# A change to a kernel

A Trainium2 kernel in raw Bass. Each change is traced through the code before it is run; then its result is given, and at the end why.

## The inputs

From the reference program:

~~~python
D_MODEL = 1024
BATCH = 1
SEQ = 1024
DEPTH = 2
CHUNK = 64
Q_BLOCK = 128
RMS_EPS = 1e-6
ROPE_BASE = 10000.0
RET_HEADS = 8
RET_QK_DIM = D_MODEL // RET_HEADS
RET_V_DIM = 2 * RET_QK_DIM
RET_QK_WIDTH = RET_HEADS * RET_QK_DIM
RET_WIDTH = RET_HEADS * RET_V_DIM
RET_IN = 2 * RET_QK_WIDTH + 2 * RET_WIDTH
MLA_HEADS = 8
MLA_NOPE = 128
MLA_ROPE = 64
MLA_V = 128
MLA_WIDTH = MLA_HEADS * MLA_V
Q_LORA = 384
KV_LORA = 256
MLA_IN = Q_LORA + MLA_WIDTH
DEPTH_2 = 1
N_MIXERS = 2
D_FF = 4 * D_MODEL
EPS = 1e-6
GLA_HEADS = 4
GLA_DK = D_MODEL // 2
GLA_DV = D_MODEL
GLA_HEAD_K = GLA_DK // GLA_HEADS
GLA_HEAD_V = GLA_DV // GLA_HEADS
GLA_GATE_RANK = 16
GLA_GATE_NORM = 16.0
GLA_CHUNK = 64
GLA_IN = 2 * GLA_DK + 2 * GLA_DV + GLA_GATE_RANK
FOX_HEADS = 16
FOX_HEAD_DIM = D_MODEL // FOX_HEADS
FOX_BLOCK = 128
FOX_IN = 3 * D_MODEL + FOX_HEADS + D_MODEL
_drawn_inputs = setup_inputs
def setup_inputs(seed=0):
    out = dict(first_inputs(seed))
    for name, value in second_inputs(seed + 1).items():
        if name != "x":
            out[name + "_2"] = value
    return out
def setup_inputs(seed=0):
    import zlib
    import numpy as np
    out = dict(_drawn_inputs(seed))
    spreads = {}
    factors = {'g_kv': 3.085,
     'g_kv_lat': 2.745,
     'g_pre_b': 2.803,
     'g_q_lat': 4.146,
     'g_post_b': 4.077,
     'l0_b_gk_2': 3.667,
     'l0_g_onorm_2': 9.0,
     'l0_norm_ffn_2': 3.868}
    for name, (base, spread) in spreads.items():
        noise = np.random.default_rng([zlib.crc32(name.encode()), seed]).standard_normal(out[name].shape)
        drawn = base * np.exp(spread * noise) if base else spread * noise
        out[name] = __import__('jax').numpy.asarray(drawn.astype(out[name].dtype))
    for name, factor in factors.items():
        out[name] = (out[name] * factor).astype(out[name].dtype)
    return out
~~~

## The kernel

This version passes the check below. Parts that the changes do not touch are left out, as marked.

~~~python
import math
import collections
import functools
import itertools
from contextlib import ExitStack
import concourse.bass as bass
import numpy as np
from concourse import mybir
F32 = mybir.dt.float32
F32R = mybir.dt.float32r
BF16 = mybir.dt.bfloat16
U32 = mybir.dt.uint32
# ... lines 13 to 16 left out
P = 128
SEQ = 1024
# ... lines 19 to 25 left out
RV = 2 * RQK
RET_CHUNK = 64
RET_W = RET_HEADS * RV
MLA_HEADS = 8
NOPE, MROPE, MV = 128, 64, 128
Q_LORA, KV_LORA = 384, 256
GLA_HEADS = 4
GK = 128
GV = 256
GRANK = 16
# ... lines 36 to 100 left out
def retention_and_latents(nc, place, x, x_cols, gain_in, w_wide, w_narrow, gated, w, gain, g_post, x_next, g_kv, g_pre, w_lat, w_gate, g_lat,
# ... lines 102 to 106 left out
    KB = 1024
    with ExitStack() as ctx:
# ... lines 109 to 144 left out
        oS = place("ra_oS", [P, 2, RV], F32, 195 * KB + 512)
# ... lines 146 to 164 left out
        WIDES, NARROWS = KT, KT // 2
        PIECES = WIDES + NARROWS
# ... lines 167 to 203 left out
        with ExitStack() as first:
            def early_bank(name):
                return first.enter_context(nc.psum_tensor("ra_" + name, [P, HALF], F32))
            qkv_ps = [early_bank("qkv_ps0"), early_bank("qkv_ps1")]
            gate_ps, g_first, qkT_ps, s_ps, o_ps, k_ps = (
# ... lines 209 to 242 left out
        (wh_done, wl_done, gT_mm, gh_done, gl_done, y_mm, sy_done, my_done, ry_done, scaled, y_done, w_free) = (
            sem("wa_" + n) for n in ("wh_done wl_done gT_mm gh_done gl_done y_mm sy_done my_done ry_done scaled y_done "
                                     "w_free").split())
# ... lines 246 to 624 left out
        def _(act):
# ... lines 626 to 632 left out
            def square_y(t, slot, stored):
# ... lines 634 to 636 left out
                act.activation(y[:, slot, :], y_ps[slot][:, :, :].rearrange("p a n -> p (a n)"), ACT.Square,
                               accum_out=sy[:, slot:slot + 1]).then_inc(sy_done, 1)
            def square_x(t):
# ... lines 640 to 646 left out
                act.activation(x_ps[:, :, :].rearrange("p a n -> p (a n)"), staging[:, t % 2, :], ACT.Square,
                               accum_out=ss[:, t:t + 1]).then_inc(ss_done, 1)
# ... lines 649 to 769 left out
        def _(pool):
# ... lines 771 to 787 left out
            def rotate_key(t):
                H = MROPE // 2
# ... lines 790 to 796 left out
                pool.tensor_tensor(ktmp[:, H:], kr[:, 0:H], s, ALU.mult).then_inc(kr_part, 1)
                pool.wait_ge(kr_part, 2 * t + 1)
                pool.tensor_tensor(krot[:, 0, 0:H], krot[:, 0, 0:H], ktmp[:, 0:H], ALU.subtract)
                pool.tensor_tensor(krot[:, 0, H:], krot[:, 0, H:], ktmp[:, H:], ALU.add).then_inc(kr_part, 1)
# ... lines 801 to 816 left out
        def _(dve):
# ... lines 818 to 837 left out
            def norm_and_gate(s, pair, odd, t):
# ... lines 839 to 843 left out
                dve.tensor_tensor(gated_tile(odd, t), oS[:, t % 2, :], gated_tile(odd, t), ALU.mult).then_inc(G_done, 1)
# ... lines 845 to 859 left out
            def moments(s, t):
                dve.wait_ge(o_copied, s + 1)
                dve.bn_stats(bn[:, :], oS[:, t % 2, :]).then_inc(bn_part, 1)
# ... lines 863 to 883 left out
            def values_lower(s, t):
                dve.wait_ge(vh_done, s + 1)
                dve.scalar_tensor_tensor(vl[:, t % 2, :], qkv_ps[t % 2][:, 2 * RQK:QKV], xrms[:, 1, t:t + 1],
                                         vh[:, t % 2, :].bitcast(F32), ALU.mult, ALU.subtract).then_inc(vl_done, 1)
# ... lines 888 to 967 left out
        def _(dve):
            def g_lower(t, slot):
                for q in range(NQ):
                    dve.wait_ge(gh_done, t * NQ + q + 1)
                    dve.tensor_tensor(gl[:, slot, 4 * q:4 * q + 4, :], g_ps[q][:, :].rearrange("p (k n) -> p k n", k=4),
                                      gh[:, slot, 4 * q:4 * q + 4, :].bitcast(F32), ALU.subtract).then_inc(gl_done, 1)
# ... lines 974 to 1051 left out
        def _(pe):
            def project(out, t, weights, at, rows, first_at=None):
                hi, lo = weights
                for kt in rows:
                    if first_at is not None:
                        pe.wait_ge(inl_done, first_at + kt + 1)
                    for i, (a, b) in enumerate(((tokl, hi), (tokh, lo), (tokh, hi))):
                        last = pe.matmul(out, a[:, kt, t * P:(t + 1) * P], b[:, kt, at:at + HALF],
                                         start=(kt == 0 and i == 0), stop=(kt == KT - 1 and i == 2))
                return last
# ... lines 1062 to 1073 left out
            def attend(s, h, t, older):
                pe.wait_ge(sT_done, s + 1)
                pe.wait_ge(vl_done, s + 1)
                if older:
                    pe.wait_ge(o_copied, s)
# ... lines 1079 to 1092 left out
            def step(s, h, t, weights, older, pair=None, between=lambda: None, middle=lambda: None):
                if older >= 2:
                    pe.wait_ge(vl_done, s - 1)
# ... lines 1096 to 1100 left out
                project(out, t, weights, 0, range(KT // 2, KT), as_they_come).then_inc(qkv_mm, 1)
# ... lines 1102 to 1106 left out
                if pair is not None:
                    if older:
                        pe.wait_ge(silu_done, NT * pair + t)
                    project(gate_ps[:, :], t, weights, QKV, range(KT), None if older else KT).then_inc(gate_mm, 1)
# ... lines 1111 to 1124 left out
            def odd_head(pair):
                h = 2 * pair + 1
                pe.wait_ge(inl_done, splits(pair, PIECES - 1))
# ... lines 1128 to 1138 left out
            pe.wait_ge(inl_done, splits(pair, PIECES - 1))
# ... lines 1140 to 1142 left out
            pe.wait_ge(vl_done, LAST)
# ... lines 1144 to 1157 left out
        def _(pe):
# ... lines 1159 to 1185 left out
            def project(t):
                pe.wait_ge(xl_done, 2 * t + 2)
                if t == 1:
                    pe.wait_ge(y_done, NT - 1)
                if t >= 2:
                    pe.wait_ge(lat_done, t - 1)
                for kt in range(KT):
                    if t == 0:
                        pe.wait_ge(ll_done, kt + 1)
                    for out, a, b in ((kv_ps[t % 2][:, 0:KVW], 0, KVW), (cq_ps[t % 2][:, 0:Q_LORA], KVW, WL)):
                        for i, (xx, ww) in enumerate(((xl, lh), (xh, ll), (xh, lh))):
                            last = pe.matmul(out, xx[kt // 4][:, kt % 4, t * P:(t + 1) * P], ww[:, kt, a:b],
                                             start=(kt == 0 and i == 0), stop=(kt == KT - 1 and i == 2))
                last.then_inc(lat_mm, 1)
# ... lines 1200 to 1279 left out
def attention(place, sems, banks, kv, cq, spare, gains, w_head, silu_gate, con, ident, staging, gated):
# ... lines 1281 to 1284 left out
    H = MLA_HEADS
    KB = 1024
# ... lines 1287 to 1320 left out
    s_ps, T_ps, j_ps, v_ps = banks
    rope_in, w_in, raw_gained = sem("rope_in"), sem("w_in"), sem("raw_gained")
# ... lines 1323 to 1326 left out
    (mask_done, wh_done, wl_done, vh_done, vl_done, rh_done, rl_done, j_mm, jh_done, jl_done, s_mm, max_done,
     exp_done, inv_done, prob_done, T_mm, Th_done, Tl_done, v_mm, g_done) = (
        sem(n) for n in ("mask_done wh_done wl_done vh_done vl_done rh_done rl_done j_mm jh_done jl_done s_mm max_done "
# ... lines 1330 to 1336 left out
        return TG * h + groups(i)[-1][0]
    def before(h, i, n):
# ... lines 1339 to 1346 stand in the diff
            head(2 * pair + 1, 1, False, 2)
            head(2 * pair + 2, 0, False, 2)
        head(H - 3, 1, False, 2)
        head(H - 2, 0, False, 1)
        head(H - 1, 1, False, 0)
    def sync(sp, meanwhile):
# ... lines 1353 to 1360 left out
        def load_rotary(h, u):
            if type(h) is not int or h:
# ... lines 1363 to 1367 left out
        def head(h, u, first, behind):
# ... lines 1369 to 1374 left out
            if not first:
                store(h - 1, 1 - u)
                if behind:
                    sp.wait_ge(g_out[1 - u], 8 * (h + 1 - (1 - u)))
            if behind:
                load_gate(h + 1, 1 - u)
            else:
                meanwhile(sp, False)
# ... lines 1383 to 1390 left out
    def scalar(act, meanwhile):
        def w_upper(h, part, first=False):
# ... lines 1393 to 1399 stand in the diff
        def v_upper(h, slot):
            wait_alone(act)
            act.activation(vh[:, slot, :, :], v[:, :, ds(h * MV, MV)], ACT.Copy).then_inc(vh_done, 1)
        def r_upper(h, half):
            act.wait_ge(twice_in, 32 * h + 32)
# ... lines 1405 to 1411 stand in the diff
        def transposed_upper(h, i):
            for g, k0, nk in groups(i):
                act.wait_ge(T_mm, TG * h + g + 1)
                if g == groups(i)[0][0] and (i > 1 or type(h) is not int or h):
# ... lines 1416 to 1418 left out
        def exponential(h, i, older):
# ... lines 1420 to 1423 left out
            act.activation(prob[:, i % 2, 0:w], s_ps[i % 2][:, :, :].rearrange("p a n -> p (a n)")[:, 0:w], ACT.Exp,
                           bias=nmax[:, i % 2:i % 2 + 1], accum_out=rsum[:, i % 2:i % 2 + 1]).then_inc(exp_done, 1)
        def head(h, u, first, behind):
            for i in range(NT):
                if i == 1 and not first:
                    transposed_upper(h - 1, NT - 1)
# ... lines 1430 to 1441 stand in the diff
                    meanwhile(act, i)
                    continue
                if i == 1:
                    v_upper(h + 1, 1 - u)
                if i in (2, 4) and behind > 1:
                    w_upper(h + 2, i // 2 - 1)
                if i == 5:
                    r_upper(h + 1, 0)
        def r_copy(t):
# ... lines 1451 to 1453 left out
            act.activation(qr[:, t % 2, :], (j_ps, v_ps)[t % 2][:, :], ACT.Copy, scale=SCALE).then_inc(qr_done, 1)
# ... lines 1455 to 1457 left out
        w_upper(0, 0, True)
        w_upper(0, 1, True)
        for t in range(NT):
# ... lines 1461 to 1463 left out
                r_copy(t + 3)
# ... lines 1465 to 1477 stand in the diff
    def w_lower(dve, h, part):
        dve.wait_ge(wh_done, 2 * h + part + 1)
        for k in ((2, 3, 4), (0, 1))[part]:
            last = dve.scalar_tensor_tensor(wl[:, k, :], raw[:, k, :], gains[:, k:k + 1],
                                            wh[:, k, :].bitcast(F32), ALU.mult, ALU.subtract)
        last.then_inc(wl_done, 1)
    def w_lower_apart(pool, h, part):
        at = slice(*((2, 5), (0, 2))[part])
        n = at.stop - at.start
# ... lines 1487 to 1493 stand in the diff
        eng.tensor_tensor(vl[:, slot, :, :], v[:, :, ds(h * MV, MV)], vh[:, slot, :, :].bitcast(F32),
                          ALU.subtract).then_inc(vl_done, 1)
# ... lines 1496 to 1499 left out
    def gpsimd(pool):
# ... lines 1501 to 1507 left out
        for t in range(NT):
# ... lines 1509 to 1514 left out
            c = cos[:, t:t + 1, :].broadcast_to([P, H, W])
            s = sin[:, t:t + 1, :].broadcast_to([P, H, W])
# ... lines 1517 to 1525 left out
        def head(h, u, first, behind):
            if first:
# ... lines 1528 to 1548 stand in the diff
                                         ALU.mult, ALU.subtract).then_inc(jl_done, 1)
            else:
                dve.tensor_tensor(kl[:, u, at], bank[:, :], kh[:, u, at].bitcast(F32), ALU.subtract).then_inc(jl_done, 1)
# ... lines 1552 to 1570 left out
        def gate(h, j, slot):
# ... lines 1572 to 1574 left out
            at = slice(2 * j * P, (2 * j + 2) * P)
            dve.tensor_tensor(sg[:, slot, at], v_ps[:, 0:2 * P], sg[:, slot, at], ALU.mult).then_inc(g_done, 1)
# ... lines 1577 to 1605 stand in the diff
        gate(H - 1, 3, 1)
        meanwhile(dve, NT + 1)
    def tensor(pe, meanwhile):
# ... lines 1609 to 1612 left out
            return pe.matmul(out, ah, bh, start=False, stop=stop)
        def project(h, g, first=False):
# ... lines 1615 to 1624 stand in the diff
                last = three(project_bank(g, first)[:, :], ((wh[:, k, :], wl[:, k, :]), (sh[:, src, at], sl[:, src, at])),
                             k == ks[0], k == ks[-1])
            last.then_inc(j_mm, 1)
# ... lines 1628 to 1634 stand in the diff
            q = slice(i * P, (i + 1) * P)
            for c in range(i // 4 + 1):
# ... lines 1637 to 1654 left out
        def values(h, j, slot):
            pe.wait_ge(Tl_done, last_group(h, 2 * j + 1) + 1)
            if j == 0:
                pe.wait_ge(vl_done, h + 1)
            else:
                pe.wait_ge(g_done, 4 * h + j)
            for k in range(2 * j + 2):
                a = P if k == 2 * j + 1 else 0
                last = three(v_ps[:, a:2 * P], ((vh[:, slot, k, :], vl[:, slot, k, :]), (pth[:, k, a:], ptl[:, k, a:])),
                             k == 0, k == 2 * j + 1)
            last.then_inc(v_mm, 1)
# ... lines 1666 to 1685 stand in the diff
            for k in range(3):
                last = three((j_ps, v_ps)[t % 2][:, :],
# ... lines 1688 to 1693 left out
        for t in range(NT):
# ... lines 1695 to 1706 left out
                pe.wait_ge(qrT_copied, t - 1)
            for k in range(4):
# ... lines 1709 to 1715 stand in the diff
        pe.wait_ge(qrT_copied, NT)
        heads(pe, head)
        meanwhile(pe, 0)
        transposes(H - 1, NT - 1, 2)
        meanwhile(pe, 1)
        values(H - 1, 3, 1)
    return (Attended(sg[:, (H - 1) % 2, :], j_mm, s_mm, exp_done, v_mm, g_done, g_out, qrT_mm),
# ... lines 1723 to 1745 left out
def gla_heads(place, sems, banks, xT, gain, w_qk, w_vr, w_low, w_up, b_gk, masks, which, ident, neghalf, staging, arrived, gated, wb):
    KB = 1024
# ... lines 1748 to 1759 left out
    vrh = place("gl_vrh", [P, KT, 2 * GV], F32R, 80 * KB)
    vrl = place("gl_vrl", [P, KT, 2 * GV], F32R, 96 * KB)
    LOW = 6 * GRANK
    low_w = place("gl_low_w", [P, KT, LOW], F32R, 124 * KB)
    raw = staging
    raw_low = staging[:, 0, 0:KT * LOW].rearrange("p (k n) -> p k n", k=KT)
    bias = place("gl_bias", [P, GLA_HEADS], F32, 79 * KB + 768)
# ... lines 1767 to 1773 stand in the diff
    b = place("gl_b", [P, SEQ], F32, 128 * KB)
    EXPONENTS = NL * BT * QUERIES + (NL - 1) * HALF + HALF
# ... lines 1776 to 1780 left out
    q = place("gl_q", [P, SEQ], F32, 132 * KB)
    k = place("gl_k", [P, SEQ], F32, 188 * KB)
# ... lines 1783 to 1788 stand in the diff
    R = place("gl_R", [P, GV], F32, 196 * KB)
    ones = place("gl_ones", [P, P], F32, 76 * KB)
    mask = place("gl_mask", [P, P], U32, 76 * KB + 512)
    so = place("gl_so", [P, 8], F32, 79 * KB + 832)
    mo = place("gl_mo", [P, 2], F32, 79 * KB + 864)
    ro = place("gl_ro", [P, 2], F32, 79 * KB + 896)
    j_ps, vr_ps, l_ps, T_ps, o_ps, k_ps = banks
# ... lines 1796 to 1800 left out
    (ones_set, low_w_high, low_w_done, low_mm, low_high_done, low_done, up_high_done, up_done, wh_done, wl_done, z_mm, mn_done, d_done, e_done, ln_done, la_done, b_done, sub_done, exp_done,
     mul_done, qk_mm, qk_copied, vr_mm, silu_done, score_mm, part_done, mask_done, attend_mm, R_done,
     o_copied, sq_done, mo_done, ro_done, G_done) = (sem(n) for n in (
        "ones_set low_w_high low_w_done low_mm low_high_done low_done up_high_done up_done wh_done wl_done z_mm mn_done d_done e_done ln_done la_done b_done sub_done exp_done "
        "mul_done qk_mm qk_copied vr_mm silu_done score_mm part_done mask_done attend_mm R_done "
        "o_copied sq_done mo_done ro_done G_done").split())
    H = GLA_HEADS
    LAST = H * NT
    PIECES = 6
# ... lines 1810 to 1844 left out
    def sync(sp, meanwhile):
        def load_piece(h, i):
            sp.wait_ge(wl_done, PIECES * h + i - 1)
# ... lines 1848 to 1854 left out
        def store(s, h, t):
            sp.wait_ge(G_done, s + 1)
            sp.dma_start(gated[t * P:(t + 1) * P, ds(h * GV, GV)], sr[:, t, :]).then_inc(g_out[t], 16)
# ... lines 1858 to 1899 left out
    def piece_upper(act, h, i):
        up_, _, rows, n = piece_rows(i)
        act.wait_ge(raw_in[i % 2], 16 * (PIECES // 2 * h + i // 2 + 1))
# ... lines 1903 to 1912 left out
    def scalar(act, meanwhile):
        def w_upper(h, i):
            piece_upper(act, h, i)
        def low_copy(half):
            at = slice(half * HALF, (half + 1) * HALF)
            act.wait_ge(low_mm, half + 1)
            act.activation(low_high[:, at], vr_ps[half][0:LOW, :], ACT.Copy).then_inc(low_high_done, 1)
# ... lines 1920 to 1925 left out
        def exponentials(h, c):
            act.wait_ge(sub_done, 2 * h + c + 1)
            act.activation(lv_main[c][:, :], lv_main[c][:, :], ACT.Exp, scale=INV_NORM)
            act.activation(lv_rest[c][:, 1, :], lv_rest[c][:, 1, :], ACT.Exp, scale=INV_NORM)
            act.activation(lv_rest[c][:, 0, :], b[:, c * HALF:(c + 1) * HALF], ACT.Exp, scale=INV_NORM)
            act.activation(last_decay[:, BT * c:BT * (c + 1)],
                           b[:, c * HALF:(c + 1) * HALF].rearrange("p (t n) -> p t n", n=P)[:, :, P - 1],
                           ACT.Exp, scale=INV_NORM).then_inc(exp_done, 1)
        def qk_copy(h, g):
            act.wait_ge(qk_mm, 4 * h + g + 1)
            dst, scale = ((q, GK ** -0.5), (k, 1.0))[g % 2]
            act.activation(dst[:, g // 2 * HALF:(g // 2 + 1) * HALF], j_ps[:, g % 2, :], ACT.Copy,
                           scale=scale).then_inc(qk_copied, 1)
        def evacuate(s, h, t, older):
# ... lines 1940 to 1942 left out
            act.activation(v[:, t % 4, :], vr_ps[t % 2][:, 0:GV], ACT.Copy)
            if older:
                act.wait_ge(g_out[t], 16 * h)
            act.activation(sr[:, t, :], vr_ps[t % 2][:, GV:], ACT.Silu).then_inc(silu_done, 1)
        def output(s, t, older):
            act.wait_ge(attend_mm, s + 1)
            if older or t >= 2:
# ... lines 1950 to 1956 stand in the diff
                evacuate(s, h, t, older)
                if older or t >= 3:
                    _, tt = before(h, t, 3)
                    output(s - 3, tt, older if t >= 3 else older)
                if more and t < 2:
# ... lines 1962 to 1979 stand in the diff
        for half in range(2):
            wb.split[0](act, half=half)
        log_gates(0, 0)
        act.wait_ge(wb.y_mm, NT)
        w_upper(0, 2)
        w_upper(0, 3)
        qk_copy(0, 1)
        w_upper(0, 4)
        w_upper(0, 5)
        low_copy(1)
        exponentials(0, 0)
        qk_copy(0, 2)
        log_gates(0, 1)
        qk_copy(0, 3)
        heads(act, head)
        for s in range(LAST - 3, LAST):
            output(s, s % NT, 1)
            meanwhile(act, s - LAST + NT + 3)
    def gpsimd_early(pool):
        pool.wait_ge(wb.attended, 4 * MLA_HEADS)
        for part in aT_parts:
            pool.memset(part[:], 0.0)
        pool.memset(ones[:], 1.0).then_inc(ones_set, 1)
    def gpsimd(pool):
        def rms_o(s, t):
            pool.wait_ge(sq_done, s + 1)
# ... lines 2006 to 2020 left out
    def piece_lower(dve, h, i):
        up_, lo_, rows, n = piece_rows(i)
        dve.wait_ge(wh_done, PIECES * h + i + 1)
# ... lines 2024 to 2040 left out
    def vector(dve, meanwhile):
        def w_lower(h, i):
            piece_lower(dve, h, i)
# ... lines 2044 to 2048 left out
        def split_gates(h, only=None):
# ... lines 2050 to 2068 left out
        def exponents(h, c, older):
            dve.wait_ge(b_done, c + 1 if type(h) is int and h == 0 else h + 2)
            if older:
                dve.wait_ge(attend_mm, (h - 1) * NT + BT * c + BT)
            at = slice(c * HALF, (c + 1) * HALF)
            for level, n in enumerate(GLA_BLOCKS):
                if level:
                    src = b[:, at].rearrange("p (g n) -> p g n", n=n)
                    dve.tensor_tensor(keys(c, level).rearrange("p (g n) -> p g n", n=n),
                                      src[:, :, n - 1:n].broadcast_to([P, HALF // n, n]), src, ALU.subtract)
                for r in range(3):
                    src = b[:, at].rearrange("p (t g x) -> p t g x", t=BT, x=4 * n)
                    dve.tensor_tensor(by_reference(c, level, r), behind_reference(b[:, at], level, r),
                                      src[:, :, :, (r + 1) * n - 1:(r + 1) * n].broadcast_to([P, BT, 32 // n, (3 - r) * n]),
                                      ALU.subtract)
            n = GLA_HALF
            src = b[:, at].rearrange("p (t u n) -> p t u n", u=2, n=n)
            dst = halves(c).rearrange("p (t u n) -> p t u n", u=2, n=n)
            mid = src[:, :, 0, n - 1:n].broadcast_to([P, BT, n])
            dve.tensor_tensor(dst[:, :, 0, :], mid, src[:, :, 0, :], ALU.subtract)
            dve.tensor_tensor(dst[:, :, 1, :], src[:, :, 1, :], mid, ALU.subtract)
            src = b[:, at].rearrange("p (t n) -> p t n", n=P)
            dve.tensor_tensor(lv_rest[c][:, 1, :].rearrange("p (t n) -> p t n", n=P),
                              src[:, :, P - 1:P].broadcast_to([P, BT, P]), src, ALU.subtract).then_inc(sub_done, 1)
# ... lines 2093 to 2113 left out
        def carry_state(s, t, older):
            dve.wait_ge(attend_mm, s + 1)
            if t == 0:
                dve.tensor_copy(R[:, :], k_ps[:, 0:GV]).then_inc(R_done, 1)
# ... lines 2118 to 2156 left out
        def head(h, older, more):
            for t in range(NT):
                step(h * NT + t, h, t, older)
                if more and t < 2:
# ... lines 2161 to 2182 stand in the diff
        wb.split[1](dve)
        dve.wait_ge(ones_set, 1)
# ... lines 2185 to 2188 left out
        w_lower(0, 2)
        w_lower(0, 3)
        for slot in range(2):
            dve.wait_ge(wb.x_out[slot], 16 * NT // 2)
        exponents(0, 0, 0)
        low_rest(1)
        w_lower(0, 4)
        w_lower(0, 5)
# ... lines 2197 to 2207 left out
    def tensor(pe, meanwhile):
# ... lines 2209 to 2215 left out
        def project_low(half):
# ... lines 2217 to 2224 left out
            pe.matmul(vr_ps[half][0:LOW, :], low_w[:, KT - 1, :], xh[:, KT - 1, at], start=False, stop=True).then_inc(low_mm, 1)
        def gates(h, only=None):
# ... lines 2227 to 2234 left out
        def project_qk(h, g):
# ... lines 2236 to 2239 left out
            transposed_product(j_ps[:, g % 2, :], qkh, qkl, slice(g % 2 * GK, (g % 2 + 1) * GK), g // 2).then_inc(qk_mm, 1)
        def project_vr(s, h, t, older):
            if t == 0:
                pe.wait_ge(wl_done, PIECES * h + PIECES)
# ... lines 2244 to 2251 left out
            last.then_inc(vr_mm, 1)
        def attend(s, t, older):
# ... lines 2254 to 2260 stand in the diff
                pe.matmul(o_ps[:, 0:GV], lv_rest[c][:, 0, at], R[:, :], start=False, stop=True)
            pe.matmul(k_ps[:, 0:GV], kt_[:, :], v[:, t % 4, :], start=True, stop=True).then_inc(attend_mm, 1)
# ... lines 2263 to 2276 left out
        def head(h, older, more):
            for t in range(NT):
# ... lines 2279 to 2282 left out
                if older or t >= 2:
                    hh, tt = before(h, t, 2)
# ... lines 2285 to 2290 left out
            if more:
                pe.wait_ge(mul_done, 2 * h + 2)
                pe.wait_ge(wl_done, PIECES * h + PIECES + 2)
# ... lines 2294 to 2318 left out
def attention_closing(place, sems, banks, xT, w, x, g_post, ident, neghalf, staging, arrived, x_next, gated, at):
    KB = 1024
# ... lines 2321 to 2376 left out
        for kt in range(3, KW):
# ... lines 2378 to 2391 left out
    def w_upper(act, kt):
        act.wait_ge(raw_in[kt % 2], 16 * (kt // 2 + 1))
        if kt == 0:
            act.wait_ge(at.j_mm, 4 * MLA_HEADS)
        if kt == 5:
            act.wait_ge(at.s_mm, NT * MLA_HEADS)
        act.activation(wh[kt][:, :], staging[:, kt % 2, :], ACT.Copy).then_inc(wh_done, 1)
# ... lines 2399 to 2413 left out
    def square_y(act, t):
        act.wait_ge(y_mm, t + 1)
        act.activation(xl[:, :, t * P:(t + 1) * P], y_ps[t % 2][:, :, :].rearrange("p a (k n) -> p (a k) n", n=P), ACT.Square,
                       accum_out=ss[:, t % 2:t % 2 + 1]).then_inc(ss_done, 1)
    def square_x(act, t):
        act.wait_ge(y_done, t + 1)
        act.activation(xl[:, :, t * P:(t + 1) * P], y[:, t % 2, :].rearrange("p (k n) -> p k n", k=KT), ACT.Square,
                       accum_out=sx[:, t % 2:t % 2 + 1]).then_inc(sx_done, 1)
# ... lines 2422 to 2462 left out
    def w_lower(dve, kt):
        dve.wait_ge(wh_done, kt + 1)
        dve.tensor_tensor(wl[kt][:, :], staging[:, kt % 2, :], wh[kt][:, :].bitcast(F32), ALU.subtract).then_inc(wl_done, 1)
    def g_lower(dve, t, half):
        dve.wait_ge(gh_done, 2 * t + half + 1)
        n = min(4 * half + 4, OWN)
        last = dve.tensor_tensor(glo[t % 2][:, 4 * half:n, :], g_place(t)[:, 4 * half:n, :],
                                 gh[t % 2][:, 4 * half:n, :].bitcast(F32), ALU.subtract)
        if half:
            last = dve.tensor_tensor(glo[t % 2][:, OWN, :], own(t), gh[t % 2][:, OWN, :].bitcast(F32), ALU.subtract)
        last.then_inc(gl_done, 1)
# ... lines 2474 to 2488 left out
    def x_lower(dve, t, half):
        dve.wait_ge(xh_done, 2 * t + half + 1)
        dve.tensor_tensor(xl[:, 4 * half:4 * half + 4, t * P:(t + 1) * P],
# ... lines 2492 to 2506 stand in the diff
    def vector(dve, later):
        for t in range(1, NT):
# ... lines 2509 to 2512 left out
            if t + 1 < NT:
                for half in range(2):
                    g_lower(dve, t + 1, half)
# ... lines 2516 to 2530 left out
    def multiply(pe, t, kt):
# ... lines 2532 to 2542 left out
                                 start=(kt == 0 and i == 0), stop=(kt == KW - 1 and i == 2))
# ... lines 2544 to 2550 stand in the diff
            multiply(pe, 0, kt)
# ... lines 2552 to 2561 left out
def gla_closing(place, sems, banks, xT, w, gain, x, ident, neghalf, staging, arrived, x_next, gated, gl, wb):
    KB = 1024
    KW = w.shape[0] // P
    OWN = GV // P
# ... lines 2566 to 2636 left out
    def w_upper(act, kt):
        act.wait_ge(raw_in[kt % 2], 16 * (kt // 2 + 1))
        if kt == 0:
            act.wait_ge(gl.qk_mm, 4 * GLA_HEADS)
        if kt == 2:
            act.wait_ge(gl.b_done, GLA_HEADS + 1)
        if kt == 3:
            act.wait_ge(gl.mul_done, 2 * GLA_HEADS)
            act.wait_ge(gl.score_mm, GLA_HEADS * NT - 4)
        if kt == 4:
            act.wait_ge(gl.vr_mm, GLA_HEADS * NT)
        act.activation(wh[kt][:, :], staging[:, kt % 2, :], ACT.Copy,
                       scale=gain[:, kt % OWN:kt % OWN + 1]).then_inc(wh_done, 1)
# ... lines 2650 to 2658 left out
    def square_x(act, t):
        act.wait_ge(y_done, t + 1)
        act.activation(xl[:, :, t * P:(t + 1) * P], y[:, t % 2, :].rearrange("p (k n) -> p k n", k=KT), ACT.Square,
                       accum_out=sx[:, t % 2:t % 2 + 1]).then_inc(sx_done, 1)
# ... lines 2663 to 2700 left out
    def w_lower(dve, kt):
        dve.wait_ge(wh_done, kt + 1)
        dve.scalar_tensor_tensor(wl[kt][:, :], staging[:, kt % 2, :], gain[:, kt % OWN:kt % OWN + 1],
                                 wh[kt][:, :].bitcast(F32), ALU.mult, ALU.subtract).then_inc(wl_done, 1)
    def g_lower(dve, t, half):
        dve.wait_ge(gh_done, 2 * t + half + 1)
        dve.tensor_tensor(glo[t % 2][:, 4 * half:4 * half + 4, :], g_ps[half][:, :].rearrange("p (k n) -> p k n", k=4),
                          gh[t % 2][:, 4 * half:4 * half + 4, :].bitcast(F32), ALU.subtract).then_inc(gl_done, 1)
# ... lines 2709 to 2818 left out
def feed_forward(place, sems, banks, x, xT, gain, w1, w2, g_final, neghalf, staging, arrived, out, gl, wc):
    KB = 1024
    NC = D_FF // HALF
    FT = HALF // P
# ... lines 2823 to 2826 left out
    hh = place("ff_hh", [P, FT, SEQ], F32R, 80 * KB)
# ... lines 2828 to 2839 left out
     wl_done, f_mm, relu_done, sq_done, hh_done, hl_done, y_mm, y_added, fin_done) = (
# ... lines 2841 to 2881 left out
    def w_upper(act, c, n):
        act.wait_ge(raw_in[n % 2], 64 * c + 16 * (n // 2) + 16)
        if n < 4:
            for k in range(2):
                kt = 2 * n + k
                last = act.activation(w1h[n][:, k, :], raw[:, n % 2, k * HALF:(k + 1) * HALF], ACT.Copy,
                                      scale=gain[:, kt:kt + 1])
        else:
            last = act.activation(w2h[n - 4][:, :], raw[:, n % 2, :], ACT.Copy)
        last.then_inc(wh_done, 1)
# ... lines 2892 to 2901 left out
    def scalar(act):
        def groups(c, first):
            for j in range(8):
# ... lines 2905 to 2911 left out
                act.wait_ge(sq_done, 8 * c + j + 1)
                act.activation(hh[:, j % 4, j // 4 * HALF:(j // 4 + 1) * HALF], f_ps[j % 2][:, :], ACT.Copy).then_inc(hh_done, 1)
# ... lines 2914 to 2921 left out
        for t in range(NT - 1):
            act.wait_ge(y_added, NT * END + t + 1)
            act.activation(xl[:, :, t * P:(t + 1) * P], acc[t][:, :].rearrange("p (k n) -> p k n", k=KT), ACT.Square,
                           accum_out=ss[:, t:t + 1]).then_inc(ss_done, 1)
        for half in range(2):
            act.wait_ge(y_added, NT * END + NT + half)
            act.activation(xl[:, 4 * half:4 * half + 4, (NT - 1) * P:NT * P],
                           acc[NT - 1][:, half * HALF:(half + 1) * HALF].rearrange("p (k n) -> p k n", k=4), ACT.Square,
                           accum_out=ss[:, NT - 1 + half:NT + half]).then_inc(ss_done, 1)
# ... lines 2931 to 2942 left out
    def w_lower(dve, c, n):
        dve.wait_ge(wh_done, 8 * c + n + 1)
        if n < 4:
            for k in range(2):
                kt = 2 * n + k
                last = dve.scalar_tensor_tensor(w1l[n][:, k, :], raw[:, n % 2, k * HALF:(k + 1) * HALF],
                                                gain[:, kt:kt + 1], w1h[n][:, k, :].bitcast(F32),
                                                ALU.mult, ALU.subtract)
        else:
            last = dve.tensor_tensor(w2l[n - 4][:, :], raw[:, n % 2, :], w2h[n - 4][:, :].bitcast(F32), ALU.subtract)
        last.then_inc(wl_done, 1)
# ... lines 2954 to 2959 left out
    def vector(dve):
        def groups(c, first):
            for j in range(8):
                dve.wait_ge(relu_done, 8 * c + j + 1)
                dve.scalar_tensor_tensor(f_ps[j % 2][:, :], f_ps[j % 2][:, :], 0.0, relu[:, :], ALU.max,
                                         ALU.mult).then_inc(sq_done, 1)
# ... lines 2966 to 3023 left out
        def outer(c, t, first, apart=False):
# ... lines 3025 to 3064 left out
def build(nc, t, out):
# ... lines 3066 to 3075 left out
    with ExitStack() as whole:
# ... lines 3077 to 3085 left out
        def place(name, shape, dt, offset):
            return nc.alloc_sbuf_tensor_at(name, shape, dt, offset=floor + offset)
        KB = 1024
# ... lines 3089 to 3091 left out
        with ExitStack() as opening:
            first = [opening.enter_context(nc.semaphore(n)) for n in (
# ... lines 3094 to 3104 left out
        with ExitStack() as first:
            def bank(name, shape=(P, HALF)):
                return first.enter_context(nc.psum_tensor(name, list(shape), F32))
# ... lines 3108 to 3210 left out
~~~

## The check

Each version is built for the chip and then run in the instruction-level simulator with its race detector on. The run must end, and the outputs must be finite and agree with the reference within bounds. A version can fail by a data race, a semaphore race, a deadlock, NaN or inf, wrong values, a read of memory that it has not written, or a refusal by the build. The simulator fills memory that was never written with NaN and refuses most reads of bytes that still belong to an earlier tile.

## Change 1, to the kernel above

~~~diff
--- before.py
+++ after.py
@@ -1339,8 +1339,17 @@
         return (h, i - n) if i >= n else (h - 1, i - n + NT)
     def projection(g):
         return ((2, 3, 4), (0, 1))[g // 2], ((cqh, cql), (kvh, kvl))[g // 2], g % 2
+    FIRST = (0, 2, 1, 3)
+    def last_head(h):
+        return type(h) is int and h == H - 1
+    def place_of(h, g, first):
+        return FIRST.index(g) if first or last_head(h) else g
     def project_bank(g, first):
-        return v_ps if first and g % 2 else j_ps
+        return v_ps if first and FIRST.index(g) % 2 else j_ps
+    def projected(i, behind):
+        return {2: i < 4, 1: i in (0, 2), 0: i in (0, 1)}[behind]
+    def projection_at(h, i, behind):
+        return (h + 1, i) if behind else (h, 2 * i + 1)
     def heads(eng, head):
         head(0, 0, True, 2)
         with eng.Fori(0, (H - 4) // 2) as pair:
@@ -1393,7 +1402,7 @@
             if part == 0:
                 act.wait_ge(w_in, 16 * h + 16)
             if not first:
-                act.wait_ge(j_mm, 4 * h - 2 + 2 * part)
+                act.wait_ge(j_mm, 3 + part if type(h) is int and h == 1 else 4 * h - 2 + 2 * part)
             for k in ((2, 3, 4), (0, 1))[part]:
                 last = act.activation(wh[:, k, :], raw[:, k, :], ACT.Copy, scale=gains[:, k:k + 1])
             last.then_inc(wh_done, 1)
@@ -1405,7 +1414,7 @@
             at = slice(half * HALF, (half + 1) * HALF)
             act.activation(rh[:, at], twice[:, at], ACT.Copy).then_inc(rh_done, 1)
         def project_upper(h, u, g, first=False):
-            act.wait_ge(j_mm, 4 * h + g + 1)
+            act.wait_ge(j_mm, 4 * h + place_of(h, g, first) + 1)
             dst, scale = ((qh, SCALE), (kh, 1.0))[g // 2]
             act.activation(dst[:, u, g % 2 * HALF:(g % 2 + 1) * HALF], project_bank(g, first)[:, :], ACT.Copy,
                            scale=scale).then_inc(jh_done, 1)
@@ -1430,12 +1439,16 @@
                 if i and i % 2 == 0:
                     transposed_upper(h, i - 1)
                 exponential(h, i, i if first else 2)
-                if i == 1 and behind:
-                    project_upper(h + 1, 1 - u, i)
+                if first and i == 0:
+                    project_upper(0, 0, 3, True)
+                    w_upper(1, 1)
+                hh, g = projection_at(h, i, behind)
+                if i == 1 and projected(i, behind):
+                    project_upper(hh, 1 - u if behind else u, g)
                 if i % 2:
                     transposed_upper(h, i - 1)
-                if i in (0, 2, 3) and behind:
-                    project_upper(h + 1, 1 - u, i)
+                if i != 1 and projected(i, behind):
+                    project_upper(hh, 1 - u if behind else u, g)
                 if i == 0:
                     r_upper(h, 1)
                 if not behind:
@@ -1465,13 +1478,13 @@
             act.wait_ge(qrT_mm, t + 1)
             act.activation(qrT[:, :, t * P:(t + 1) * P], T_ps[t % 2][:, :].rearrange("p (a n) -> p a n", a=4),
                            ACT.Copy).then_inc(qrT_copied, 1)
-        for g in range(4):
-            project_upper(0, 0, g, True)
-        r_upper(0, 0)
-        w_upper(1, 0)
-        w_upper(1, 1)
         act.wait_ge(v_copied, NT)
         v_upper(0, 0)
+        project_upper(0, 0, 0, True)
+        project_upper(0, 0, 2, True)
+        r_upper(0, 0)
+        project_upper(0, 0, 1, True)
+        w_upper(1, 0)
         heads(act, head)
         transposed_upper(H - 1, NT - 1)
         meanwhile(act, NT)
@@ -1487,7 +1500,7 @@
         pool.wait_ge(wh_done, 2 * h + part + 1)
         pool.tensor_tensor(raw[:, at, :], raw[:, at, :], gains[:, at].unsqueeze(2).broadcast_to([P, n, P]), ALU.mult)\
             .then_inc(raw_gained, 1)
-        pool.wait_ge(raw_gained, 2 * h + part - 1)
+        pool.wait_ge(raw_gained, 2 * h + part - 2)
         pool.tensor_tensor(wl[:, at, :], raw[:, at, :], wh[:, at, :].bitcast(F32), ALU.subtract).then_inc(wl_done, 1)
     def v_lower(eng, h, slot):
         eng.wait_ge(vh_done, h + 1)
@@ -1528,21 +1541,19 @@
                 pool.wait_ge(rl_done, 1)
             r_lower(pool, h, 1)
             if behind:
-                if first:
-                    pool.wait_ge(vl_done, 1)
                 v_lower(pool, h + 1, 1 - u)
             for part in range(2):
                 if behind > 1:
                     w_lower_apart(pool, h + 2, part)
             if behind:
                 r_lower(pool, h + 1, 0)
-        pool.wait_ge(wl_done, 2)
-        w_lower_apart(pool, 1, 0)
+        v_lower(pool, 0, 0)
+        pool.wait_ge(wl_done, 3)
         w_lower_apart(pool, 1, 1)
         heads(pool, head)
     def vector(dve, meanwhile):
         def project_lower(h, u, g, first=False):
-            dve.wait_ge(jh_done, 4 * h + g + 1)
+            dve.wait_ge(jh_done, 4 * h + place_of(h, g, first) + 1)
             at, bank = slice(g % 2 * HALF, (g % 2 + 1) * HALF), project_bank(g, first)
             if g < 2:
                 dve.scalar_tensor_tensor(ql[:, u, at], bank[:, :], SCALE, qh[:, u, at].bitcast(F32),
@@ -1577,29 +1588,35 @@
         def head(h, u, first, behind):
             for i in range(NT):
                 maximum(h, i)
+                if not behind and i % 2:
+                    meanwhile(dve, i)
                 if i == 1 and not first:
                     transposed_lower(h - 1, NT - 1)
                 if i and i % 2 == 0:
                     transposed_lower(h, i - 1)
                 normalise(h, i)
-                if i == 1 and behind:
-                    project_lower(h + 1, 1 - u, i)
+                if first and i == 0:
+                    project_lower(0, 0, 3, True)
+                hh, g = projection_at(h, i, behind)
+                if i == 1 and projected(i, behind):
+                    project_lower(hh, 1 - u if behind else u, g)
                 if i == 1 and not first:
                     gate(h - 1, 3, 1 - u)
                 if i >= 3 and i % 2:
                     gate(h, (i - 3) // 2, u)
                 if i % 2:
                     transposed_lower(h, i - 1)
-                if i in (0, 2, 3) and behind:
-                    project_lower(h + 1, 1 - u, i)
-                if not behind:
+                if i != 1 and projected(i, behind):
+                    project_lower(hh, 1 - u if behind else u, g)
+                if not behind and i % 2 == 0:
                     meanwhile(dve, i)
         w_lower(dve, 0, 0)
         w_lower(dve, 0, 1)
-        for g in range(4):
-            project_lower(0, 0, g, True)
+        project_lower(0, 0, 0, True)
+        project_lower(0, 0, 2, True)
         r_lower(dve, 0, 0)
-        v_lower(dve, 0, 0)
+        project_lower(0, 0, 1, True)
+        w_lower(dve, 1, 0)
         heads(dve, head)
         transposed_lower(H - 1, NT - 1)
         meanwhile(dve, NT)
@@ -1615,10 +1632,10 @@
             if g % 2 == 0:
                 pe.wait_ge(wl_done, 2 * h + g // 2 + 1)
             ks, (sh, sl), half = projection(g)
-            if first and g >= 2:
-                pe.wait_ge(jl_done, g - 1)
+            if first and FIRST.index(g) >= 2:
+                pe.wait_ge(jl_done, FIRST.index(g) - 1)
             if not first:
-                pe.wait_ge(jl_done, 4 * h + g)
+                pe.wait_ge(jl_done, 3 if type(h) is int and h == 1 and g == 0 else 4 * h + place_of(h, g, first))
             at = slice(half * HALF, (half + 1) * HALF)
             for k in ks:
                 src = k - 2 if g < 2 else k
@@ -1628,7 +1645,10 @@
         def scores(h, i, u, older):
             if older >= 2:
                 pe.wait_ge(exp_done, NT * h + i - 1)
+            opening = type(h) is int and h == 0
             if i == 0:
+                pe.wait_ge(jl_done, 4 * h + 2 if opening or last_head(h) else 4 * h + 4)
+            if (opening or last_head(h)) and i == 4:
                 pe.wait_ge(jl_done, 4 * h + 4)
             if i % 4 == 0:
                 pe.wait_ge(rl_done, 2 * h + i // 4 + 1)
@@ -1666,20 +1686,23 @@
         def head(h, u, first, behind):
             for i in range(NT):
                 scores(h, i, u, i if first else 2)
-                if i == 0 and behind:
-                    project(h + 1, 0)
+                if first and i == 0:
+                    project(0, 3, True)
+                hh, g = projection_at(h, i, behind)
+                if i == 0 and projected(i, behind):
+                    project(hh, g)
                 if i == 1 and not first:
                     transposes(h - 1, NT - 1, 2)
-                if i == 1 and behind:
-                    project(h + 1, 1)
+                if i == 1 and projected(i, behind):
+                    project(hh, g)
                 if i == 1 and not first:
                     values(h - 1, 3, 1 - u)
                 if i >= 3 and i % 2:
                     values(h, (i - 3) // 2, u)
                 if i:
                     transposes(h, i - 1, i - 1 if first else 2)
-                if 1 < i < 4 and behind:
-                    project(h + 1, i)
+                if i > 1 and projected(i, behind):
+                    project(hh, g)
         def rotary(t):
             if t >= 2:
                 pe.wait_ge(qr_done, t - 1)
@@ -1709,7 +1732,7 @@
                 last = pe.transpose(T_ps[t % 2][:, k * P:(k + 1) * P], rot[:, t % 2, k * P:(k + 1) * P], ident[:])
             last.then_inc(qrT_mm, 1)
         pe.wait_ge(qr_done, NT)
-        for g in range(4):
+        for g in FIRST[:3]:
             project(0, g, True)
         pe.wait_ge(mask_done, 1)
         pe.wait_ge(v_copied, NT)
@@ -1767,7 +1790,7 @@
     up_raw = place("gl_up_raw", [LOW, GK], F32, 79 * KB + 256)
     up_high = place("gl_up_high", [LOW, GK], F32R, 197 * KB)
     up = place("gl_up", [LOW, GK], F32R, 197 * KB + 512)
-    parts = place("gl_parts", [LOW, 2], F32, 198 * KB)
+    parts = place("gl_parts", [LOW, 2], F32, 79 * KB + 928)
     low_high = place("gl_low_high", [LOW, SEQ], F32R, 112 * KB)
     low = place("gl_low", [LOW, SEQ], F32R, 144 * KB)
     mn = place("gl_mn", [P, 2, SEQ], F32, 64 * KB)
@@ -1783,6 +1806,7 @@
     v = place("gl_v", [P, 4, GV], F32, 72 * KB)
     sr = place("gl_sr", [P, NT, GV], F32, 172 * KB)
     oS = place("gl_oS", [P, 2, GV], F32, 192 * KB)
+    osq = place("gl_osq", [P, GV], BF16, 198 * KB)
     aT = place("gl_aT", [P, P], F32, 195 * KB)
     aT_parts = [place("gl_aT_even", [P, P], F32, 78 * KB + 256), place("gl_aT_odd", [P, P], F32, 78 * KB + 768)]
     kt_ = place("gl_kt_", [P, P], F32, 195 * KB + 512)
@@ -1950,7 +1974,7 @@
                 act.wait_ge(G_done, s - 1)
             act.activation(oS[:, t % 2, :], o_ps[:, 0:GV], ACT.Copy).then_inc(o_copied, 1)
             act.wait_ge(o_copied, s + 1)
-            act.activation(o_ps[:, 0:GV], oS[:, t % 2, :], ACT.Square, accum_out=so[:, t % 2:t % 2 + 1]).then_inc(sq_done, 1)
+            act.activation(osq[:, :], oS[:, t % 2, :], ACT.Square, accum_out=so[:, t % 2:t % 2 + 1]).then_inc(sq_done, 1)
         def head(h, older, more):
             for t in range(NT):
                 s = h * NT + t
@@ -1962,18 +1986,22 @@
                     w_upper(h + 1, t)
                 if more and t == 2:
                     up_upper(act, h + 1)
-                if t == 3:
+                if t == 2:
                     exponentials(h, 1)
                 if more and t == 5:
                     log_gates(h + 1)
                 if not more:
                     meanwhile(act, t)
             if more:
-                for g in range(4):
-                    w_upper(h + 1, 2 + g)
-                    qk_copy(h + 1, g)
-                    if g == 0:
-                        exponentials(h + 1, 0)
+                w_upper(h + 1, 2)
+                w_upper(h + 1, 3)
+                qk_copy(h + 1, 0)
+                w_upper(h + 1, 4)
+                exponentials(h + 1, 0)
+                qk_copy(h + 1, 1)
+                w_upper(h + 1, 5)
+                qk_copy(h + 1, 2)
+                qk_copy(h + 1, 3)
         act.wait_ge(wb.y_done, NT)
         low_copy(0)
         qk_copy(0, 0)
@@ -2161,22 +2189,23 @@
                     w_lower(h + 1, t)
                 if more and t == 2:
                     up_lower(dve, h + 1)
+                if t == 2:
+                    exponents(h, 1, older)
                 if t == 3:
-                    exponents(h, 1, older)
-                if t == 4:
                     products(h, 1)
                 if more and t == 5:
                     split_gates(h + 1)
                 if more and t == 6:
                     dve.wait_ge(exp_done, 2 * h + 2)
                     sum_gates(h + 1)
-                if more and t == 7:
-                    exponents(h + 1, 0, 1)
                 if not more:
                     meanwhile(dve, t)
             if more:
-                for i in range(2, PIECES):
-                    w_lower(h + 1, i)
+                w_lower(h + 1, 2)
+                w_lower(h + 1, 3)
+                exponents(h + 1, 0, 1)
+                w_lower(h + 1, 4)
+                w_lower(h + 1, 5)
                 products(h + 1, 0)
         dve.wait_ge(wb.x_out[0], 16 * NT // 2)
         low_rest(0)
@@ -2254,7 +2283,7 @@
             c, at = t // BT, slice(t % BT * P, (t % BT + 1) * P)
             pe.wait_ge(mask_done, s + 1)
             if older:
-                pe.wait_ge(sq_done, s)
+                pe.wait_ge(o_copied, s)
                 pe.wait_ge(R_done, s)
             pe.matmul(o_ps[:, 0:GV], aT[:, :], v[:, t % 4, :], start=True, stop=(t == 0))
             if t:
@@ -2492,15 +2521,13 @@
                           x_ps[half][:, :].rearrange("p (k n) -> p k n", k=4),
                           xh[:, 4 * half:4 * half + 4, t * P:(t + 1) * P].bitcast(F32), ALU.subtract).then_inc(xl_done, 1)
     def vector_meanwhile(dve, i):
-        if 1 <= i <= 5:
-            w_lower(dve, i - 1)
-        if i in (5, 6):
-            g_lower(dve, 0, i - 5)
-        if i == 7:
-            w_lower(dve, 5)
+        if 2 <= i <= 6:
+            w_lower(dve, i - 2)
+        if i in (6, 7):
+            g_lower(dve, 0, i - 6)
         if i == NT:
-            w_lower(dve, 6)
-            w_lower(dve, 7)
+            for kt in (5, 6, 7):
+                w_lower(dve, kt)
         if i == NT + 1:
             for half in range(2):
                 g_lower(dve, 1, half)
@@ -2544,7 +2571,7 @@
         if kt == KW - 1:
             last.then_inc(y_mm, 1)
     def tensor_meanwhile(pe, point):
-        for kt in ((0,), (1, 2, 3))[point]:
+        for kt in ((0, 1), (2, 3))[point]:
             multiply(pe, 0, kt)
     def tensor(pe):
         for kt in range(4, KW):
~~~

### Trace

1. Hunks in order.
- Helpers: `FIRST`, `last_head`, `place_of`, `project_bank` (j_ps or v_ps), `projected`, `projection_at`.
- ACT: `w_upper` waits `3 + part` for head 1; `project_upper` waits by place; head 0 takes projection 3 and `w_upper(1, 1)`; the prologue is reordered with `v_upper(0, 0)` first.
- Pool: `raw_gained` threshold, `v_lower(0, 0)` taken over from DVE, only `w_lower_apart(1, 1)` kept in the prologue.
- DVE: `project_lower` by place, `w_lower(1, 0)` taken over, odd `meanwhile` moved after `maximum`.
- PE: `jl_done` thresholds, projections spread over head 0 and the last head.
- GLA: `parts` moves to 79 KB + 928; new `osq` BF16 at 198 KB; Square goes to `osq`; `attend` waits `o_copied`; `exponents(h, 1)` and `products(h, 1)` move earlier, and the head tail is reordered.
- Closing: `w_lower` and `g_lower` come later on DVE; `multiply(0, 1)` comes earlier on PE.

2. Opening projections. The order is g = 0, 2, 1, 3, so places are 0, 1, 2, 3 and banks j, v, j, v. PE waits: none, none, `jl_done` 1, `jl_done` 2. DVE lowers 0, 2, 1 in the prologue and 3 in head 0, so count 1 means j_ps is free and count 2 means v_ps is free. ACT waits `j_mm` 1, 2, 3, 4 and DVE waits `jh_done` 1, 2, 3, 4 in that same order. v_ps was last used by `r_copy`, and `pe.wait_ge(qr_done, NT)` closes that.

3. Does `scores(0, i)` read an unwritten half? For i below 4 it needs query half 0 and key half 0, which are g 0 and 2; `jl_done` 2 covers both. From i = 4 it waits 4. The halves are disjoint from what g 1 and 3 write.

4. Can `values(0, 0)` overwrite v_ps while projection 3 is still being read? It runs on PE at i = 3, before the i = 4 wait. But at i = 1 PE runs `project(1, 1)`, which waits `4 * 1 + 1` = 5, so the read for count 4 is over. `project(1, 0)` waits 3, which is place 2, the last head-0 user of j_ps.

5. Does head 0 cycle? PE: scores(0,0), project(0,3) (jl 2), project(1,0) (wl 3, jl 3). ACT: exponential, `project_upper` (j_mm 4), `w_upper(1,1)` (j_mm 4). DVE: maximum, normalise, `project_lower` for 3, then for (1,0). All counts come from earlier instructions. Pool waits `wl_done` 3 (DVE) and `wh_done` 4 (ACT in head 0), and PE first needs `wl_done` 4 at project(1,2), i = 2. No cycle.

6. Weights. `w_upper(1, 0)` overwrites wh 2..4, read by g 0 and 1, done at j_mm 3; `w_upper(1, 1)` overwrites wh 0..1, read by g 2 and 3, done at 4. DVE's `w_lower(1,0)` overwrites wl 2..4 after `wh_done` 3, which follows j_mm 3. For head 2 the old formula gives 6 and 8, right for natural order 5..8. `wl_done`: DVE makes 1, 2, 3, then Pool alone, held by `pool.wait_ge(wl_done, 3)`. No two engines increment it unordered.

7. `raw_gained`: the first call is (1,1), count 1, threshold 2 + 1 - 2 = 1. Then (2,0): 2 and 2; (2,1): 3 and 3; (3,0): 4 and 4. Each waits exactly for its own multiply. Pool scales raw columns 0..1 in place, while DVE reads 2..4 and applies the gain itself.

8. `vl_done` is now Pool's alone, so the removed `wait_ge(vl_done, 1)` has nothing left to order. `v_upper(0, 0)` waits `v_copied` NT as before; the body of `wait_alone` and the producer of `v_copied` are left out.

9. Last head, H = 8. Head 6 has behind 1: project(7,0) at i = 0 and (7,2) at i = 2, places 0 and 1. Head 7: i = 0 gives g = 1, i = 1 gives g = 3, places 2 and 3. PE waits `jl_done` 28, 29, 30, 31. All use j_ps since first is False. Scores(7,0) waits 30 and scores(7,4) waits 32. In the `Fori`, h is symbolic, so `last_head` is false and the natural order holds; head 5 projects head 6 fully.

10. Closing: `w_upper` kt = 0 waits `j_mm` 32, now met at PE i = 1 of head 7. Suppose ACT runs it already at i = 0. PE needs `jl_done` 31, from DVE i = 0, which needs ACT's `project_upper` of g = 1, printed before `meanwhile(act, i)`. It can be met.

11. DVE meanwhile now runs kt 0..4 at i = 2..6, with g halves at 6 and 7 and kt 5, 6, 7 at NT. No write is earlier than before, so no overlay is taken sooner; the order inside `wl_done` is kept. An early wait at odd i comes after `maximum`, so ACT's exponential of that i can proceed to its own meanwhile; its preceding `transposed_upper(7, i-1)` needs only the previous normalise. One risk remains: `w_upper(7)` needs the staging slot freed by `w_lower(5)`, now at NT after `transposed_lower(7,7)`. If ACT ran it at i = 7 this would cycle; ACT's schedule is left out, and nothing printed shows that.

12. `multiply(0, 1)` at point 0 needs wl 2 and g half 0, made at DVE i = 3 and i = 6, both before DVE awaits `transposes(7, 7)`. Accumulation order 0..7 is unchanged.

13. GLA space. `ro` ends at 79 KB + 904, `parts` takes 928..936, and `vrh` starts at 80 KB: free among printed names. `osq` takes 198 KB to 198 KB + 512; `up` ends exactly at 198 KB. Neighbours above are left out. The Trainium skill's ScalarE table page says the operands may be SBUF or PSUM, bf16 or fp32, with the accumulator output; `so` stays F32, so the sum is not low precision.

14. o_ps: Square no longer touches it; its ACT reader is the copy, which increments `o_copied`. `pe.wait_ge(o_copied, s)` covers copy s-1. Two Squares write osq on ACT with `o_copied` waited between; nobody reads osq, and the Trainium skill's PSUM page calls the ScalarE queue strict FIFO.

15. `exponents(h, 1)` at t = 2 still waits `attend_mm` for all of head h-1. PE attends with lag 3, so head h-1's t = 7 is attended at t = 2, and needs nothing that DVE makes after t = 1: met. ACT's `exponentials(h, 1)` follows `sub_done`, and `products(h, 1)` at t = 3 finds `exp_done` 2h+2. Does ACT overwrite `last_decay` 4..7 before DVE used it for head h-1? The carry for t = 7 precedes `exponents` if its lag is at most 3, since `step` is printed first; the lag is in left-out lines.

16. Tail. ACT: pieces 2, 3, qk 0, piece 4, exponentials, qk 1, piece 5. DVE: lower 2, 3, exponents, lower 4, 5, products. Piece 4 loads at `wl_done` 6h+3, piece 5 at 6h+4, both lowered earlier. Exponentials need exponents, which need no later ACT work; lower 5 waits for piece 5, issued after them. No cycle.

17. Weighing: no printed line gives a fault. The riskiest access is projection 3 of head 0 in v_ps, closed by project(1,1)'s wait for 5. Remaining doubt lies in unseen overlays near 198 KB, the carry lag, and the ACT meanwhile schedule. The forecast is a pass.

Verdict before the run: it passes the check (chance of passing: 80 in 100).

### Result

The version passed the check.

## Why change 1 passed

A near version failed with a data race:

~~~text
PsumBankConflict: PSUM bank conflict (core 0): PE WRITE(gl_o_ps) and the earlier Activation WRITE(gl_o_ps) both use PSUM bank 6, partitions 0-31, and nothing orders them: the earlier instruction is Activation instruction #1166 and engine PE is only synchronized with Activation instructions through #1165.
Prior Instruction I-11380 : ACT Activation wait:S[gl_o_copied]>=1 out=[dt.float32@gl_o_ps_set+256:[[512, 128], [1, 256]], dt.float32@gl_so_9821_set:[[8, 128], [1, 1]]] in=[dt.float32@gl_oS_9813_set:[[512, 128], [1, 256]], 0, 1, 0] func=ActivationFunctionType.Square  update:S[gl_sq_done]++1
[cut]
~~~

From that version to this one:

~~~diff
--- before.py
+++ after.py
@@ -1791,5 +1791,5 @@
     up_high = place("gl_up_high", [LOW, GK], F32R, 197 * KB)
     up = place("gl_up", [LOW, GK], F32R, 197 * KB + 512)
-    parts = place("gl_parts", [LOW, 2], F32, 198 * KB)
+    parts = place("gl_parts", [LOW, 2], F32, 79 * KB + 928)
     low_high = place("gl_low_high", [LOW, SEQ], F32R, 112 * KB)
     low = place("gl_low", [LOW, SEQ], F32R, 144 * KB)
@@ -1807,4 +1807,5 @@
     sr = place("gl_sr", [P, NT, GV], F32, 172 * KB)
     oS = place("gl_oS", [P, 2, GV], F32, 192 * KB)
+    osq = place("gl_osq", [P, GV], BF16, 198 * KB)
     aT = place("gl_aT", [P, P], F32, 195 * KB)
     aT_parts = [place("gl_aT_even", [P, P], F32, 78 * KB + 256), place("gl_aT_odd", [P, P], F32, 78 * KB + 768)]
@@ -1974,5 +1975,5 @@
             act.activation(oS[:, t % 2, :], o_ps[:, 0:GV], ACT.Copy).then_inc(o_copied, 1)
             act.wait_ge(o_copied, s + 1)
-            act.activation(o_ps[:, GV:2 * GV], oS[:, t % 2, :], ACT.Square, accum_out=so[:, t % 2:t % 2 + 1]).then_inc(sq_done, 1)
+            act.activation(osq[:, :], oS[:, t % 2, :], ACT.Square, accum_out=so[:, t % 2:t % 2 + 1]).then_inc(sq_done, 1)
         def head(h, older, more):
             for t in range(NT):
~~~

The most breakable place is `attend`. Its hunk replaces `pe.wait_ge(sq_done, s)` with `pe.wait_ge(o_copied, s)`, so PE starts writing o_ps once the Copy of step s-1 is done, while that step's Square may still run. This is safe only because Square no longer touches PSUM: `act.activation(osq[:, :], oS[:, t % 2, :], ACT.Square, ...)`. With `osq` in SBUF at 198 KB, the Copy is the last ACT access to o_ps that PE must wait for.

The near version had the same Square writing `o_ps[:, GV:2 * GV]`. The message names PE's write and Activation #1166, the Square waiting `S[gl_o_copied]>=1`; PE was synchronized only through #1165, likely the Copy. The two use disjoint columns, 0 to 255 and 256 to 511, but both lie in bank 6. The rule is in the message and in the Trainium skill's PSUM page: two engines on one bank and quadrant must be ordered, whatever the columns. In the kernel before the change, Square also wrote o_ps, and `pe.wait_ge(sq_done, s)` protected it.

Moving `parts` to 79 KB + 928 clears 198 KB for `osq`; no run that keeps both there is shown.

On a chip. No chip run of this version is shown, and a pass in the simulator leaves that open.

The trace in hindsight. The forecast was right. Step 14 decided it: Square leaves o_ps, and `o_copied` at s covers copy s-1, which is what the near version's message turns on. Step 17 ranked another access riskiest, but step 14 had closed this one.

Step 11 is false in "needs only the previous normalise": at odd i from 3, PE runs `values(7, (i-3)//2)` before `transposes(7, i-1)`, and that also waits `Tl_done`, and `vl_done` or `g_done`. DVE issues its share in earlier iterations, so no cycle follows.

Steps 8, 10, 11, 12, 13 and 15 rested partly on left-out lines: the `v_copied` producer, ACT's closing schedule, the waits in `multiply`, overlays near 198 KB and the carry lag. The pass settles these doubts for the simulator.

To carry over. When a PE wait is moved from an engine's last instruction to an earlier one, check that every later instruction of that engine that the old wait covered has left the PSUM bank and quadrant, or is ordered against PE's access in another way; other columns of the same bank do not help.
